# A change to a kernel

A Trainium2 kernel in Tile. Each change is traced through the code before it is run; then its result is given, and at the end why.

## The inputs

From the reference program:

~~~python
D_MODEL = 1024
BATCH = 1
SEQ = 1024
DEPTH = 2
N_HEADS = 16
N_KV_HEADS = 2
HEAD_DIM = 64
GROUP = N_HEADS // N_KV_HEADS
ROT_DIM = HEAD_DIM // 4
ROPE_THETA = 500000.0
WINDOW = 128
BLOCK = 128
CONV_CH = D_MODEL // 2
CONV_WIDTH = 31
D_FF = -(-(8 * D_MODEL) // (3 * 256)) * 256
EPS = 1e-6
Q_W = N_HEADS * HEAD_DIM
KV_W = N_KV_HEADS * HEAD_DIM
IN_W = Q_W + 2 * KV_W + 2 * CONV_CH + 2 * D_MODEL
SPLITS = tuple(int(s) for s in np.cumsum([Q_W, KV_W, KV_W, CONV_CH, CONV_CH, D_MODEL])[:])
kernel_name = "hybrid_swa_sink_conformer_gated"
_drawn_inputs = setup_inputs
def setup_inputs(seed: int = 0) -> dict:
    key = jax.random.key(seed)
    ks = jax.random.split(key, 16)
    f32 = jnp.float32
    def nrm(k, shape, scale):
        return jax.random.normal(k, shape, f32) * scale
    return {
        "x": nrm(ks[0], (BATCH, SEQ, D_MODEL), 1.0),
        "norm_mix": 1.0 + nrm(ks[1], (DEPTH, D_MODEL), 0.02),
        "w_in": nrm(ks[2], (DEPTH, D_MODEL, IN_W), D_MODEL ** -0.5),
        "q_norm": 1.0 + nrm(ks[3], (DEPTH, HEAD_DIM), 0.02),
        "k_norm": 1.0 + nrm(ks[4], (DEPTH, HEAD_DIM), 0.02),
        "sinks": nrm(ks[5], (DEPTH, N_HEADS), 0.5),
        "conv_w": nrm(ks[6], (DEPTH, CONV_WIDTH, CONV_CH), CONV_WIDTH ** -0.5),
        "conv_b": nrm(ks[7], (DEPTH, CONV_CH), 0.02),
        "conv_ln_g": 1.0 + nrm(ks[8], (DEPTH, CONV_CH), 0.02),
        "conv_ln_b": nrm(ks[9], (DEPTH, CONV_CH), 0.02),
        "w_conv_out": nrm(ks[10], (DEPTH, CONV_CH, D_MODEL), CONV_CH ** -0.5),
        "w_out": nrm(ks[11], (DEPTH, D_MODEL, D_MODEL), D_MODEL ** -0.5),
        "norm_ffn": 1.0 + nrm(ks[12], (DEPTH, D_MODEL), 0.02),
        "w_gate_up": nrm(ks[13], (DEPTH, D_MODEL, 2 * D_FF), D_MODEL ** -0.5),
        "w_down": nrm(ks[14], (DEPTH, D_FF, D_MODEL), D_FF ** -0.5),
    }
def setup_inputs(seed=0):
    import zlib
    import numpy as np
    out = dict(_drawn_inputs(seed))
    spreads = {}
    factors = {'norm_mix': 4.544,
     'q_norm': 8.0,
     'k_norm': 8.0,
     'sinks': 28.707,
     'conv_b': 3.132,
     'conv_ln_g': 5.149,
     'conv_ln_b': 5.727,
     'norm_ffn': 2.893}
    for name, (base, spread) in spreads.items():
        noise = np.random.default_rng([zlib.crc32(name.encode()), seed]).standard_normal(out[name].shape)
        drawn = base * np.exp(spread * noise) if base else spread * noise
        out[name] = __import__('jax').numpy.asarray(drawn.astype(out[name].dtype))
    for name, factor in factors.items():
        out[name] = (out[name] * factor).astype(out[name].dtype)
    return out
~~~

## The kernel

This version passes the check below. Parts that the changes do not touch are left out, as marked.

~~~python
import heapq
import itertools
from contextlib import ExitStack
import numpy as np
import concourse.bass as bass
import concourse.tile as tile
from concourse import mybir
from concourse.masks import make_identity
from concourse._compat import with_exitstack
F32 = mybir.dt.float32
F32R = mybir.dt.float32r
U32 = mybir.dt.uint32
AF = mybir.ActivationFunctionType
ALU = mybir.AluOpType
AX = mybir.AxisListType
PSUM = bass.MemoryType.PSUM
DRAM = bass.MemoryType.DRAM
P = 128
T = 1024
D = 1024
DEPTH = 2
KD = D // P
NB = T // P
HD = 64
NH = 16
CC = 4
CW = 31
DFF = 2816
NF = DFF // P
EPS = 1e-6
NEG = -1.0e30
HALF = 512
V_GM = 0
V_GF = 8
V_GQ = 16
V_GK = 17
V_CB = 18
V_LG = 22
V_LB = 26
V_CWT = 30
V_SK = V_CWT + CC * CW
NV = V_SK + NH
W_Q, W_K, W_V, W_U, W_UG, W_GA, W_GB = 0, 8, 9, 10, 14, 18, 26
@with_exitstack
def trunk(ctx, tc, xT, win, wcv, wout, wgu, wdn, vecs, cosT, sinT, outT):
    nc = tc.nc
    def pool(name, bufs=1, space=None, stack=None, side=None):
        kw = dict(name=name, bufs=bufs, reuse_waits="tile")
        if side is not None:
            kw["side"] = side
        if space is not None:
            kw["space"] = space
        if space is DRAM:
            kw.pop("reuse_waits")
        return (stack or ctx).enter_context(tc.tile_pool(**kw))
    cst = pool("cst")
    tp = pool("t")
    sm = pool("sm", 2)
    dp = pool("dp", 1, DRAM)
    hlp = wp = psm = None
    order = ctx.enter_context(tc.manual_schedule(engines=MAN))
    ident = cst.tile([P, P], F32, name="ident")
    make_identity(nc, ident)
    onesD = cst.tile([P, 1], F32, name="onesD")
    nc.gpsimd.memset(onesD, 1.0 / D)
    onesC = cst.tile([P, 1], F32, name="onesC")
    nc.gpsimd.memset(onesC, 1.0 / HALF)
    onesmat = cst.tile([P, P], F32, name="onesmat")
    nc.gpsimd.memset(onesmat, 1.0)
    meanmat = cst.tile([P, P], F32, name="meanmat")
    nc.gpsimd.memset(meanmat, 1.0 / HALF)
    blk1 = cst.tile([P, 2], F32, name="blk1")
# ... lines 73 to 75 left out
    mprev = cst.tile([P, P], F32, name="mprev")
# ... lines 77 to 79 left out
    mneg = cst.tile([P, P], F32, name="mneg")
# ... lines 81 to 83 left out
    mhalf = cst.tile([P, 16], F32, name="mhalf")
    nc.gpsimd.memset(mhalf, -0.5)
    vec = []
    for l in range(DEPTH):
        v = cst.tile([P, NV], F32, name=f"vec{l}")
# ... lines 89 to 103 left out
    def fetch(limit=len(wseq)):
        limit = min(limit, wends[part[0]])
        while given[2] < limit and given[2] <= given[0] + AHEAD + 1:
            src, n = wseq[given[2]]
            raw = wp.tile([P, n], F32, tag="raw", bufs=WRAW, name="raw")
# ... lines 109 to 111 left out
        while given[1] < given[2] and given[1] <= given[0] + AHEAD:
            n = wseq[given[1]][1]
            raw = raws.pop(0)
            wh = wp.tile([P, n], F32R, tag="wh", bufs=WHI, name="wh")
            wl = wp.tile([P, n], F32R, tag="wl", bufs=WLO, name="wl")
# ... lines 117 to 120 left out
    def next_w():
        fetch()
        given[0] += 1
        return ready.pop(0)
    fw = fq = actd = tdn = sdn = None
    pieces = []
    def piece(src, n=HALF, eng=None):
        hi = fw.tile([P, n], F32R, tag="phi", bufs=NPC, name="phi")
        nc.scalar.copy(hi, src)
        lo = fw.tile([P, n], F32R, tag="plo", bufs=NPC, name="plo")
        (eng or nc.gpsimd).tensor_tensor(out=lo, in0=src, in1=hi.bitcast(F32), op=ALU.subtract)
        return hi, lo
    def wraw(src, n=KD * P):
        r = fw.tile([P, n], F32, tag="fraw", bufs=NRAW, name="fraw")
        nc.sync.dma_start(r, src)
        return r
    def fsum():
        return fw.tile([P, HALF], F32, tag="fs", bufs=4, name="fs")
    def stream(l):
# ... lines 140 to 162 left out
        for _, (a, ac), (b, bc) in DOWN:
            for p in range(NG):
                r = fw.tile([P, D], F32, tag="fraw", bufs=NRAW, name="fraw")
# ... lines 166 to 169 left out
    def ahead(n):
        while len(pieces) < n:
            p = next(fstream, None)
            if p is None:
                return
            pieces.append(p)
    def next_p():
        ahead(PAHEAD)
        return pieces.pop(0)
    clock = [0]
    events = []
    serial = itertools.count()
    def at(when, fn):
        heapq.heappush(events, (when, next(serial), fn))
    def after(n, fn):
        at(clock[0] + n, fn)
    busy = set()
    turn = [0]
    def when_free(bank, n, fn):
        def go():
            if bank in busy:
                after(0.25, go)
            else:
                fn()
        after(n, go)
    def tick():
        clock[0] += 1
        while events and events[0][0] <= clock[0]:
            heapq.heappop(events)[2]()
    def flush():
        while events:
            heapq.heappop(events)[2]()
    def mm3(ps, w, wc, x, first, last, ns=(0, 1)):
        wh, wl = w
        xh, xl = x
        for j, (a, b) in enumerate(((wh, xh), (wh, xl), (wl, xh))):
            for n in ns:
                sl = slice(n * HALF, (n + 1) * HALF)
                nc.tensor.matmul(ps[:, sl], a[:, wc], b[:, sl],
                                 start=first and j == 0, stop=last and j == 2)
    def pstile(wide=False):
        turn[0] = (turn[0] + 1) % 3 if wide else 0
        if wide and turn[0] == 2:
            return psm.tile([P, 4, 2 * P], F32, tag="S", bufs=1, name="ps").rearrange("p a b -> p (a b)")
        return psm.tile([P, T], F32, tag="ps", bufs=2, name="ps")
    def ps_pT(name):
        return psm.tile([P, HALF], F32, tag="pT", bufs=1, name=name)
    def ps_o(name):
        return psm.tile([P, HALF], F32, tag="po", bufs=1, name=name)
    def dense(xs, wide=False):
        w = next_w()
        ps = pstile(wide)
        n = len(xs)
        for k in range(n):
            mm3(ps, w, slice(k * P, (k + 1) * P), xs[k], k == 0, k == n - 1)
            if k < n - 1:
                tick()
        return ps
    def t4(name):
        return tp.tile([P, T], F32, tag="t4", bufs=T4, name=name)
    def pair(tag_i):
        h = hlp.tile([P, T], F32R, tag="hl", bufs=16, name=f"h{tag_i}")
        l_ = hlp.tile([P, T], F32R, tag="hl", bufs=16, name=f"l{tag_i}")
        return h, l_
    def split_plain(x, i):
        h, l_ = pair(i)
        nc.scalar.copy(h, x)
        nc.vector.tensor_tensor(out=l_, in0=x, in1=h.bitcast(F32), op=ALU.subtract)
        return h, l_
    def split_g(x, g, i):
        h, l_ = pair(i)
        nc.scalar.activation(h, x, AF.Copy, scale=g)
        nc.vector.scalar_tensor_tensor(out=l_, in0=x, scalar=g, in1=h.bitcast(F32),
                                       op0=ALU.mult, op1=ALU.subtract)
        return h, l_
    def sumsq(acc, x, e, first=False, add=None):
        sq = acc if e == 0 else t4("sq")
        if first:
            nc.gpsimd.tensor_tensor(out=sq, in0=x, in1=x, op=ALU.mult)
        else:
            nc.scalar.activation(sq, x, AF.Square)
        if e > 0:
            (add or nc.gpsimd).tensor_tensor(out=acc, in0=acc, in1=sq, op=ALU.add)
    def tokmean(pss, acc, ones):
        for b in range(NB):
            nc.tensor.matmul(pss[:, b:b + 1], acc[:, b * P:(b + 1) * P], ones, start=True, stop=True)
        return pss[:, 0:NB]
    def rsqrt_eps(pss, out):
        tmp = sm.tile([P, NB], F32, tag="rse", name="rse")
        nc.vector.tensor_scalar(out=tmp, in0=pss, scalar1=1.0, scalar2=EPS, op0=ALU.mult, op1=ALU.add)
        nc.gpsimd.tensor_tensor(out=out, in0=tmp, in1=mhalf[:, 0:NB], op=ALU.pow)
        return tmp
    def diag(r):
        dg = t4("dg")
        nc.vector.tensor_tensor(out=dg.rearrange("p (b c) -> p b c", b=NB),
                                in0=ident.unsqueeze(1).broadcast_to([P, NB, P]),
                                in1=r.unsqueeze(2).broadcast_to([P, NB, P]), op=ALU.mult)
        return dg
    def bcast_half(pb, dg, out, n):
        sl = slice(n * HALF, (n + 1) * HALF)
        nc.tensor.matmul(pb, onesmat, dg[:, sl], start=True, stop=True)
        nc.scalar.copy(out[:, sl], pb)
    xsp = None
    for l in range(DEPTH):
        vl = vec[l]
        def V(c, n=1):
            return vl[:, c:c + n]
# ... lines 277 to 279 left out
        if l == 0:
# ... lines 281 to 283 left out
            wp = pool("w", 1, None, rgt, "right")
            hlp = pool("hl", 1, None, rgt, "right")
            ins = ExitStack()
            ip = pool("ip", 1, None, ins)
            xin = [ip.tile([P, T], F32, name=f"xi{e}") for e in range(KD)]
            with tc.manual_schedule(engines={mybir.EngineType.SP}):
                fetch(1)
                for e in range(KD):
                    nc.sync.dma_start(xin[e], xT[e])
                    if e == 0:
                        fetch(2)
                nc.sync.dma_start(vec[1], vecs[1])
            for e in range(KD):
                x = xin[e]
                xs.append(split_g(x, V(V_GM + e), f"x{e}"))
                sumsq(acc, x, e, True, nc.vector)
            ins.close()
        mix = ExitStack()
        mp = pool("mp", 1, None, mix)
        ct = mp.tile([P, T], F32, name="ct")
        st_ = mp.tile([P, T], F32, name="st_")
        nc.sync.dma_start(ct, cosT)
        nc.sync.dma_start(st_, sinT)
        e64 = mp.tile([P, NB], F32, name="e64")
        R = mp.tile([P, T], F32, name="R")
        lsum = mp.tile([P, T], F32, name="lsum")
        yd = [dp.tile([P, T], F32, name=f"yd{l}_{c}") for c in range(CC)]
        zd = [dp.tile([P, T], F32, name=f"zd{l}_{c}") for c in range(CC)]
        mA = [dp.tile([P, T], F32, name=f"mA{l}_{i}") for i in range(8)]
        sB = [dp.tile([P, T], F32, name=f"sB{l}_{i}") for i in range(8)]
        att = ExitStack()
        ap_ = pool("ap", 1, None, att)
        rot = ap_.tile([P, T], F32, name="rot")
        nc.gpsimd.memset(rot, 0.0)
        def norm_a():
            rtok = sm.tile([P, NB], F32, tag="rtok", name="rtok")
            msx = rsqrt_eps(tokmean(ps_o("pss"), acc, onesD), rtok)
            nc.vector.tensor_scalar(out=e64, in0=msx, scalar1=HD * EPS, scalar2=None, op0=ALU.mult)
            dg = diag(rtok)
            [when_free('pT', 3 + 2 * n, lambda n=n: bcast_half(ps_pT("pb"), dg, R, n)) for n in range(2)]
        def inproj():
            return dense(xs)
        def rope(src):
            for h in range(2):
                o = h * HD
                nc.sync.dma_start(rot[o:o + 8], src[o + 8:o + 16])
                nc.sync.dma_start(rot[o + 8:o + 16], src[o:o + 8])
            nc.gpsimd.tensor_tensor(out=src, in0=src, in1=ct, op=ALU.mult)
            nc.gpsimd.tensor_tensor(out=rot, in0=rot, in1=st_, op=ALU.mult)
        def headnorm(sq, f):
            pss = ps_o("pssh")
            for b in range(NB):
                nc.tensor.matmul(pss[:, 2 * b:2 * b + 2], sq[:, b * P:(b + 1) * P], blk1,
                                 start=True, stop=True)
            ssb = sm.tile([P, NB, 2], F32, tag="ssb", name="ssb")
            nc.vector.tensor_tensor(out=ssb, in0=pss[:, 0:16].rearrange("p (b h) -> p b h", h=2),
                                    in1=e64.unsqueeze(2).broadcast_to([P, NB, 2]), op=ALU.add)
            nc.gpsimd.tensor_tensor(out=f, in0=ssb.rearrange("p b h -> p (b h)"), in1=mhalf, op=ALU.pow)
            return ssb
        def rope_add(src):
            nc.vector.tensor_tensor(out=src, in0=src, in1=rot, op=ALU.add)
        kh = [ap_.tile([P, T], F32R, name=f"kh{h}") for h in range(2)]
        kl = [ap_.tile([P, T], F32R, name=f"kl{h}") for h in range(2)]
        vv = ap_.tile([P, NB, 2, P], F32R, name="vv")
        def keys(ps):
            k32 = t4("k32")
            nc.scalar.activation(k32, ps, AF.Copy, scale=V(V_GK))
            sq = t4("sqh")
            nc.scalar.activation(sq, ps, AF.Square)
            after(1 if l else NA + 0.5, lambda: rope(k32))
            f8 = sm.tile([P, 16], F32, tag="f8", name="f8")
            def norm():
                fk = sm.tile([P, 16], F32, tag="fk", name="fk")
                headnorm(sq, fk)
                nc.vector.tensor_scalar(out=f8, in0=fk, scalar1=8.0, scalar2=None, op0=ALU.mult)
            def turn(g):
                pt = ps_pT("ptk")
                for b in range(4):
                    bb = 4 * g + b
                    nc.tensor.transpose(pt[:, b * P:(b + 1) * P], k32[:, bb * P:(bb + 1) * P], ident)
                kd = t4("kd")
                kdv = kd.rearrange("p (b h) -> p b h", b=8)
                for d in range(2):
                    nc.vector.tensor_tensor(
                        out=kdv[:, :, d * HD:(d + 1) * HD],
                        in0=pt.rearrange("p (b h) -> p b h", b=8),
                        in1=f8[:, 8 * g:8 * g + 8].unsqueeze(2).broadcast_to([P, 8, HD]), op=ALU.mult)
                when_free('po', 3, lambda: back(g, kdv, 0))
                when_free('po', 4, lambda: back(g, kdv, 1))
            def back(g, kdv, h):
                pk = ps_o("pk")
                for b in range(4):
                    nc.tensor.transpose(pk[:, b * P:(b + 1) * P], kdv[:, 2 * b + h, :], ident)
                sl = slice(g * HALF, (g + 1) * HALF)
                nc.scalar.copy(kh[h][:, sl], pk)
                nc.vector.tensor_tensor(out=kl[h][:, sl], in0=pk, in1=kh[h][:, sl].bitcast(F32),
                                        op=ALU.subtract)
# ... lines 381 to 387 left out
            def turn(g):
                pt = ps_pT("ptv")
                for b in range(4):
                    bb = 4 * g + b
                    nc.tensor.transpose(pt[:, b * P:(b + 1) * P], v32[:, bb * P:(bb + 1) * P], ident)
                ptv = pt.rearrange("p (b h d) -> p b h d", b=4, h=2)
                vs = vv[:, 4 * g:4 * g + 4]
                for h in range(2):
                    nc.scalar.copy(vs[:, :, h, 0:HD], ptv[:, :, h, :])
                    nc.vector.tensor_tensor(out=vs[:, :, h, HD:P], in0=ptv[:, :, h, :],
                                            in1=vs[:, :, h, 0:HD].bitcast(F32), op=ALU.subtract)
# ... lines 399 to 402 left out
        def conv_u(c, ps):
            ur = t4("ur")
            nc.vector.tensor_tensor(out=ur, in0=ps, in1=R, op=ALU.mult)
            held_u[c] = ur
        def conv_g(c, ps):
            ug = t4("ug")
            nc.vector.tensor_tensor(out=ug, in0=ps, in1=R, op=ALU.mult)
            nc.scalar.activation(ug, ug, AF.Sigmoid)
            a = ap_.tile([P, T + CW - 1], F32, tag="a", bufs=2, name="a")
            nc.gpsimd.memset(a[:, 0:CW - 1], 0.0)
            nc.gpsimd.tensor_tensor(out=a[:, CW - 1:], in0=held_u.pop(c), in1=ug, op=ALU.mult)
            after(6, lambda: avals.update({c: a}))
        def conv_taps():
            for c in range(CC):
# ... lines 417 to 420 left out
                y = ap_.tile([P, T], F32, tag="y", bufs=1, name="y")
# ... lines 422 to 438 left out
        def tap(when):
            if next(taps):
                conv_done[0] += 1
                when += TS
            else:
                when += 0.5
            if conv_done[0] < CC * CW:
                at(when, lambda: tap(when))
            else:
                when_free('pT', LN1, ln_mean)
        def ln_mean():
            ys = {}
            def load(c):
                ys[c] = ap_.tile([P, T], F32, tag="a", bufs=2, name="y")
                nc.sync.dma_start(ys[c], yd[c])
            def mean(n):
                sl = slice(n * HALF, (n + 1) * HALF)
                pb = ps_pT("pmu")
                nc.tensor.matmul(pb, meanmat, lsum[:, sl], start=True, stop=True)
                nc.scalar.copy(lsum[:, sl], pb)
            def center(c):
                y = ys[c]
                nc.vector.tensor_tensor(out=y, in0=y, in1=lsum, op=ALU.subtract)
                sq = s2 if c == 0 else t4("sq")
                nc.scalar.activation(sq, y, AF.Square)
                nc.sync.dma_start(yd[c], y)
                if c > 0:
                    after(2, lambda: nc.vector.tensor_tensor(out=s2, in0=s2, in1=sq, op=ALU.add))
                if c < 2:
                    load(c + 2)
            def var():
                rln = sm.tile([P, NB], F32, tag="rln", name="rln")
                rsqrt_eps(tokmean(ps_o("pssl"), s2, onesC), rln)
                load(0)
                load(1)
                def spread():
                    dg = diag(rln)
                    for n in range(2):
                        when_free('pT', 1.5 + 2 * n, lambda n=n: bcast_half(ps_pT("pb"), dg, lsum, n))
                after(4, spread)
                for c in range(CC):
                    after(10 + LC[c], lambda c=c: out(c))
            def out(c):
                y = ys[c]
                nc.vector.tensor_tensor(out=y, in0=y, in1=lsum, op=ALU.mult)
                nc.scalar.activation(y, y, AF.Silu, bias=V(V_LB + c), scale=V(V_LG + c))
                nc.sync.dma_start(zd[c], y)
                if c < 2:
                    load(c + 2)
            s2 = ap_.tile([P, T], F32, tag="y", bufs=1, name="s2")
            load(0)
            load(1)
            mean(0)
            when_free('pT', 2, lambda: mean(1))
            for c in range(CC):
                after(4 + LC[c], lambda c=c: center(c))
            when_free('po', 4 + LC[3] + 6, var)
        qready = {}
        def queries(i, ps):
            q32 = t4("q32")
            nc.scalar.activation(q32, ps, AF.Copy, scale=V(V_GQ))
            sq = t4("sqh")
            nc.scalar.activation(sq, ps, AF.Square)
            rope(q32)
            fq = sm.tile([P, 16], F32, tag="fq", bufs=3, name="fq")
            nfq = sm.tile([P, 16], F32, tag="nfq", bufs=3, name="nfq")
            sr = sm.tile([P, NB, 2], F32, tag="sr", bufs=3, name="sr")
            qs = [ap_.tile([P, T], F32R, tag="qs", bufs=QSB, name=f"qs{h}") for h in range(2)]
            def norm():
                ssb = headnorm(sq, fq)
                def finish():
                    nc.vector.tensor_scalar(out=nfq, in0=fq, scalar1=-1.0, scalar2=None, op0=ALU.mult)
                    nc.vector.tensor_tensor(out=sr.rearrange("p b h -> p (b h)"),
                                            in0=ssb.rearrange("p b h -> p (b h)"), in1=fq, op=ALU.mult)
                    nc.vector.tensor_tensor(
                        out=sr, in0=sr,
                        in1=V(V_SK + 2 * i, 2).unsqueeze(1).broadcast_to([P, NB, 2]), op=ALU.mult)
                after(5, finish)
            def split():
                rope_add(q32)
                for h in range(2):
                    hi = slice(h * HD, (h + 1) * HD)
                    lo = slice((1 - h) * HD, (2 - h) * HD)
                    nc.scalar.copy(qs[h][hi], q32[hi])
                for h in range(2):
                    hi = slice(h * HD, (h + 1) * HD)
                    lo = slice((1 - h) * HD, (2 - h) * HD)
                    after(1.5 + h, lambda hi=hi, lo=lo, h=h: nc.vector.tensor_tensor(
                        out=qs[h][lo], in0=q32[hi], in1=qs[h][hi].bitcast(F32), op=ALU.subtract))
            when_free('po', QN, norm)
            after(QSP, split)
            at(clock[0] + QSP + 3.2, lambda: qready.update({i: (fq, nfq, sr, qs)}))
        Av = {}
        def unit_s(i, j):
            fq, nfq, sr, qs = qready[i]
            hk = i // 4
            if j == 0:
                Av[i] = ap_.tile([P, T], F32, tag="A", bufs=AB, name="A")
            S = psm.tile([P, 4, 2 * P], F32, tag="S", bufs=1, name="S")
            for n in range(4):
                b, h = 2 * j + n // 2, n % 2
                qb = qs[h][:, b * P:(b + 1) * P]
                c0 = P if b == 0 else 0
                ks = slice(b * P - P + c0, (b + 1) * P)
                nc.tensor.matmul(S[:, n, c0:], qb, kh[hk][:, ks], start=True, stop=False)
                nc.tensor.matmul(S[:, n, c0:], qb, kl[hk][:, ks], start=False, stop=True)
            sc = ap_.tile([P, 4, P + 1], F32, tag="sc", bufs=SCB, name="sc")
            nc.gpsimd.tensor_copy(sc[:, :, P], sr[:, 2 * j:2 * j + 2].rearrange("p b h -> p (b h)"))
            f0 = 2 if j == 0 else 0
            nc.scalar.copy(sc[:, f0:, 0:P], S[:, f0:, P:])
            den = sm.tile([P, 4], F32, tag="den", bufs=3, name="den")
            def top():
                if j == 0:
                    nc.vector.tensor_tensor(out=sc[:, 0:2, 0:P], in0=S[:, 0:2, P:],
                                            in1=mneg.unsqueeze(1).broadcast_to([P, 2, P]), op=ALU.add)
                nc.vector.copy_predicated(
                    sc[:, f0:, 0:P], mprev.bitcast(U32).unsqueeze(1).broadcast_to([P, 4 - f0, P]),
                    S[:, f0:, 0:P])
                mx = sm.tile([P, 4], F32, tag="mx", name="mx")
                nc.vector.tensor_reduce(out=mx, in_=sc, axis=AX.X, op=ALU.max)
                nm = sm.tile([P, 4], F32, tag="nm", name="nm")
                nc.vector.tensor_tensor(out=nm, in0=mx, in1=nfq[:, 4 * j:4 * j + 4], op=ALU.mult)
                for n in range(4):
                    nc.scalar.activation(sc[:, n], sc[:, n], AF.Exp, bias=nm[:, n:n + 1],
                                         scale=fq[:, 4 * j + n:4 * j + n + 1], accum_out=den[:, n:n + 1])
            def norm():
                ri = sm.tile([P, 4], F32, tag="ri", name="ri")
                nc.vector.reciprocal(ri, den)
                for n in range(4):
                    nc.scalar.activation(sc[:, n, 0:P], sc[:, n, 0:P], AF.Copy, scale=ri[:, n:n + 1])
            after(T1, top)
            after(T2, norm)
            when_free('pT', TD, lambda: unit_t(i, j, sc))
        def unit_t(i, j, sc):
            busy.add('pT')
            pt = ps_pT("pT").rearrange("p (n q) -> p n q", n=4)
            for n in range(4):
                nc.tensor.transpose(pt[:, n], sc[:, n, 0:P], ident)
            ph = ap_.tile([P, 4, P], F32R, tag="ph", bufs=1, name="ph")
            nc.scalar.copy(ph, pt)
            pl = ap_.tile([P, 4, P], F32R, tag="pl", bufs=1, name="pl")
            after(0.6, lambda: masks(i, j, pt, ph, pl))
        def masks(i, j, pt, ph, pl):
            nc.vector.tensor_tensor(out=pl, in0=pt, in1=ph.bitcast(F32), op=ALU.subtract)
            busy.remove('pT')
            own = []
            for k, src in enumerate((ph, pl)):
                mo = ap_.tile([P, 4, P], F32R, tag=f"mo{k}", bufs=1, name="mo")
                nc.gpsimd.affine_select(out=mo, in_=src.bitcast(F32), pattern=[[0, 4], [1, P]],
                                        compare_op=ALU.is_ge, fill=0.0, base=0, channel_multiplier=-1)
                own.append(mo)
                nc.gpsimd.affine_select(out=src, in_=src.bitcast(F32), pattern=[[0, 4], [-1, P]],
                                        compare_op=ALU.is_gt, fill=0.0, base=0, channel_multiplier=1)
            when_free('po', AD - 0.6, lambda: unit_o(i, j, own, (ph, pl)))
        def unit_o(i, j, own, prv):
            hk = i // 4
            A = Av[i]
# ... lines 596 to 607 left out
            sh = sm.tile([P, 2, P], F32, tag="sh", bufs=1, name="sh")
# ... lines 609 to 611 left out
            def add():
                for h in range(2):
                    hs = slice(h * HD, (h + 1) * HD)
                    nc.vector.tensor_tensor(out=av[hs], in0=pov[hs, :, h, :], in1=sh[hs], op=ALU.add)
                busy.remove('po')
                done_o.add((i, j))
            after(1.2, add)
        gheld = {}
        def gate(ps):
            g = t4("g")
            nc.vector.tensor_tensor(out=g, in0=ps, in1=R, op=ALU.mult)
            nc.scalar.activation(g, g, AF.Sigmoid)
            return g
        done_o = set()
        def mul_a(i):
            if (i, 3) not in done_o:
                after(1, lambda: mul_a(i))
                return
            g = gheld.pop(i)
            nc.gpsimd.tensor_tensor(out=g, in0=g, in1=Av.pop(i), op=ALU.mult)
            nc.sync.dma_start(mA[i], g)
        wk, wv = next_w(), next_w()
        psk = pstile()
        psv = psm.tile([P, 4, 2 * P], F32, tag="S", bufs=1, name="psv").rearrange("p a b -> p (a b)")
# ... lines 636 to 650 left out
        def project(j):
            ps = inproj()
            if j < W_K:
                queries(j, ps)
            elif W_U <= j < W_UG:
                conv_u(j - W_U, ps)
            elif W_UG <= j < W_GA:
                conv_g(j - W_UG, ps)
            elif W_GA <= j < W_GB:
                gheld[j - W_GA] = gate(ps)
                mul_a(j - W_GA)
            else:
                nc.sync.dma_start(sB[j - W_GB], gate(ps))
        for idx, j in enumerate(INPROJ[2:-TAIL]):
            if idx == 0:
                after(NV_, lambda: values(psv))
            project(j)
            if idx == 1:
                tap(clock[0] + 2)
            if idx == 2:
                start = clock[0] + S0
                for n in range(32):
                    at(start + SP * n, lambda n=n: unit_s(n // 4, n % 4))
# ... lines 674 to 682 left out
        for c in range(CC):
            z = zp.tile([P, T], F32, tag="z", bufs=4, name="z")
            nc.sync.dma_start(z, zd[c])
            zh = zp.tile([P, T], F32R, name=f"zh{c}")
            nc.scalar.copy(zh, z)
            zl = zp.tile([P, T], F32R, name=f"zl{c}")
            nc.vector.tensor_tensor(out=zl, in0=z, in1=zh.bitcast(F32), op=ALU.subtract)
            zs.append((zh, zl))
        for j in INPROJ[-TAIL:]:
            project(j)
            tick()
        ms = []
        for i in range(8):
            ga = zp.tile([P, T], F32, tag="ga", bufs=3, name="ga")
            nc.sync.dma_start(ga, mA[i])
            gb = zp.tile([P, T], F32, tag="gb", bufs=3, name="gb")
# ... lines 699 to 710 left out
        xacc = [xp.tile([P, T], F32, name=f"xa{e}") for e in range(KD)]
        xsp = [dp.tile([P, T], F32, name=f"xs{l}_{e}") for e in range(KD)]
        actd = [dp.tile([P, T], F32, name=f"act{l}_{f}") for f in range(NF)]
        tdn = [dp.tile([P, T], F32, name=f"td{l}_{f}") for f in range(NF)]
        sdn = [dp.tile([P, D], F32, name=f"sd{l}_{f}") for f in range(NF)]
# ... lines 716 to 728 left out
        def bank(name="b"):
            return fps.tile([P, HALF], F32, tag="b", bufs=8, name=name)
        def prod(ps, a, ai, bh, bl, first, last):
            ah, al = a
            for j, (w, x) in enumerate(((ah, bh), (ah, bl), (al, bh))):
                nc.tensor.matmul(ps, w[:, ai * P:(ai + 1) * P], x, start=first and j == 0,
                                 stop=last and j == 2, skip_group_check=True)
        def prod4(ps, a, b, first, last):
            for k in range(4):
                prod(ps, a, k, b[0][:, k], b[1][:, k], first and k == 0, last and k == 3)
        bp = pool("bp", 1, None, rgt, "right")
        B = {}
        for n in ("11", "21", "22"):
            B[n] = [bp.tile([P, 4, HALF], F32R, name=f"B{n}{w}") for w in "hl"]
# ... lines 743 to 745 left out
        B["12"] = [b12p.tile([P, 4, HALF], F32R, name=f"B12{w}") for w in "hl"]
# ... lines 747 to 759 left out
        R = fp.tile([P, T], F32, name="R")
        def fnorm():
            rtok = sm.tile([P, NB], F32, tag="rtok", name="rtok")
            rsqrt_eps(tokmean(bank("pss"), acc, onesD), rtok)
            dg = diag(rtok)
            for n in range(2):
                after(4 + 2 * n, lambda n=n: bcast_half(bank("pb"), dg, R, n))
# ... lines 767 to 788 left out
        def subs(*ops):
            for o, x, y in ops:
                nc.vector.tensor_tensor(out=o, in0=x, in1=y, op=ALU.subtract)
        def finish(f, g, u, sl=slice(0, T)):
            nc.scalar.activation(g[:, sl], g[:, sl], AF.Silu)
            nc.gpsimd.tensor_tensor(out=g[:, sl], in0=g[:, sl], in1=u[:, sl], op=ALU.mult)
            if sl.stop < T:
                return
            nc.sync.dma_start(actd[f], g)
            if f < NG:
                first.append(g)
                return
            a, b = first.pop(), g
            def late():
                subs((b[:, h1], b[:, h1], a[:, h0]), (b[:, h0], b[:, h1], b[:, h0]))
                nc.sync.dma_start(tdn[f - NG], a)
                nc.sync.dma_start(tdn[f], b)
            after(3, lambda: subs((a[:, h0], a[:, h1], a[:, h0]), (a[:, h1], b[:, h1], a[:, h1])))
            after(4, late)
        def block_sums(p, when):
            lo, up = (fq.tile([P, D], F32, tag=f"dw{k}", bufs=1, name="dw") for k in range(2))
            nc.sync.dma_start(lo, wdn[l, p])
            nc.sync.dma_start(up, wdn[l, p + NG])
            def last():
                subs((up[:, h0], up[:, h0], lo[:, h0]))
                nc.sync.dma_start(sdn[p], lo)
                nc.sync.dma_start(sdn[p + NG], up)
            after(when[0], lambda: nc.vector.tensor_tensor(out=up[:, h1], in0=lo[:, h1], in1=up[:, h1], op=ALU.add))
            after(when[1], lambda: subs((lo[:, h1], lo[:, h0], lo[:, h1])))
            after(when[2], lambda: subs((lo[:, h0], up[:, h1], lo[:, h0])))
            after(when[3], last)
        h0, h1 = slice(0, HALF), slice(HALF, T)
        for n in ("t1", "t2", "t3", "t4"):
            B[n] = [btp.tile([P, 4, HALF], F32R, name=f"B{n}{w}") for w in "hl"]
# ... lines 823 to 843 left out
        fq = pool("fq", 1, None, fst)
        def half(name):
            return fq.tile([P, HALF], F32, tag="c", bufs=4, name=name)
        dve = ExitStack()
        dve.enter_context(tc.manual_schedule(engines={mybir.EngineType.DVE}))
        add = lambda o, x, y, op=ALU.add: nc.vector.tensor_tensor(out=o, in0=x, in1=y, op=op)
# ... lines 850 to 894 left out
        dst = ExitStack()
# ... lines 896 to 898 left out
        if not last:
            wp = pool("w", 1, None, rgt, "right")
            hlp = pool("hl", 1, None, rgt, "right")
            xnx = [dp.tile([P, T], F32, name=f"xn{e}") for e in range(KD)]
# ... lines 903 to 906 left out
        us = [da.tile([P, HALF], F32, name=f"us{e}") for e in range(4)]
        u3 = [da.tile([P, HALF], F32, name=f"u3{e}") for e in range(4)]
        begun = set()
        def half_of(e, n):
            x = da.tile([P, HALF], F32, tag="x", bufs=6, name="x")
            nc.sync.dma_start(x, xsp[e][:, hv[n]])
            return x
# ... lines 914 to 955 left out
        for n, (name, _, _) in enumerate(DOWN):
# ... lines 957 to 978 left out
NG = NF // 2
FORD = [f for p in range(NG) for f in (p, p + NG)]
DOWN = [("p1", (0, (0, 0)), (0, (0, 0))), ("p6", (1, (0, 0)), (1, (1, 1))), ("p2", (0, (1, 0)), (0, (1, 0))),
        ("p7", (1, (0, 1)), (1, (0, 1))), ("p5", (1, (1, 1)), (1, (0, 0))), ("p4", (0, (1, 1)), (1, (1, 0))),
        ("p3", (1, (1, 0)), (0, (1, 1)))]
HALVES = {"p2": (0, 0), "p5": (4, 1), "p4": (4, 0), "p3": (0, 1)}
NCL = 2
NPC = 7
PAHEAD = 5
NRAW = 4
FL = 3
_u = [W_U + c for c in range(CC)]
_ug = [W_UG + c for c in range(CC)]
_ga = [W_GA + i for i in range(8)]
_gb = [W_GB + i for i in range(8)]
INPROJ = [W_K, W_V, _u[0], _ug[0], 0, _u[1], _ug[1], 1, _gb[0], _u[2], 2, _ug[2], _ga[0], 3, _gb[1], _ga[1],
          4, _u[3], _ga[2], 5, _ug[3], _ga[3], 6, _gb[2], _ga[4], 7, _gb[3], _ga[5], _gb[4], _gb[5],
          _ga[6], _ga[7], _gb[6], _gb[7]]
_E = mybir.EngineType
MAN = {_E.PE}
AB = 2
AHEAD = 1
TD, AD = 7.5, 5.5
S0 = 16
SP = 6.0
TAIL = 2
T1, T2, SCB = 2.2, 3.5, 2
QSP = 7
TS = 1.42
LN1 = 7
LC = (0, 2, 7, 9)
NA = 2
NV_ = 7
FN = 6
QN = 5
QSB = 4
WRAW, WHI, WLO, T4 = 2, 3, 2, 4
def _tables():
    inv = (500000.0 ** (-np.arange(0, 16, 2) / 16)).astype(np.float32)
    ang = np.arange(T, dtype=np.float32)[:, None] * inv[None, :]
    c = np.cos(ang.astype(np.float64)).astype(np.float32).T
    s = np.sin(ang.astype(np.float64)).astype(np.float32).T
    ct = np.ones((P, T), np.float32)
    st = np.zeros((P, T), np.float32)
    for o in (0, HD):
        ct[o:o + 8] = c
        ct[o + 8:o + 16] = c
        st[o:o + 8] = -s
        st[o + 8:o + 16] = s
    return ct, st
def _tiles(w, k, n):
    L = w.shape[0]
    return np.ascontiguousarray(
        w.reshape(L, k, P, n, P).transpose(0, 3, 2, 1, 4).reshape(L, n, P, k * P))
def _layout(i):
    i = {k: np.asarray(v) for k, v in i.items()}
    vecs = np.zeros((DEPTH, P, NV), np.float32)
    for l in range(DEPTH):
        v = vecs[l]
        v[:, V_GM:V_GM + 8] = i["norm_mix"][l].reshape(8, P).T
        v[:, V_GF:V_GF + 8] = i["norm_ffn"][l].reshape(8, P).T
        v[:, V_GQ] = np.tile(i["q_norm"][l], 2)
        v[:, V_GK] = np.tile(i["k_norm"][l], 2)
        v[:, V_CB:V_CB + CC] = i["conv_b"][l].reshape(CC, P).T
        v[:, V_LG:V_LG + CC] = i["conv_ln_g"][l].reshape(CC, P).T
        v[:, V_LB:V_LB + CC] = i["conv_ln_b"][l].reshape(CC, P).T
        v[:, V_CWT:V_CWT + CC * CW] = i["conv_w"][l].reshape(CW, CC, P).transpose(2, 1, 0).reshape(P, CC * CW)
        v[:, V_SK:V_SK + NH] = np.broadcast_to(i["sinks"][l][None, :], (P, NH))
    ct, st = _tables()
    return dict(
        xT=np.ascontiguousarray(i["x"][0].T).reshape(KD, P, T),
        win=_tiles(i["w_in"], KD, 34),
        wcv=_tiles(i["w_conv_out"], CC, 8),
        wout=_tiles(i["w_out"], KD, 8),
        wgu=_tiles(i["w_gate_up"], KD, 2 * NF),
        wdn=np.ascontiguousarray(i["w_down"]).reshape(DEPTH, NF, P, D),
        vecs=vecs, cosT=ct, sinT=st,
    )
def kernel(**inputs):
    import concourse.bacc as _bacc
    from concourse.bass_utils import run_bass_kernel_spmd as _run
    nc = _bacc.Bacc("TRN2", target_bir_lowering=False, num_devices=1)
    arrays = _layout(inputs)
    args = {}
    for name, a in arrays.items():
        args[name] = nc.dram_tensor(name, a.shape, F32, kind="ExternalInput").ap()
    args["outT"] = nc.dram_tensor("outT", (KD, P, T), F32, kind="ExternalOutput").ap()
    with tile.TileContext(nc, schedule_with_timeline_sim=True) as tc:
        trunk(tc, **args)
    r = _run(nc, [arrays], core_ids=[0])
    return np.ascontiguousarray(r.results[0]["outT"].reshape(D, T).T).reshape(1, T, D)
~~~

## The check

Each version is built for the chip and then run in the instruction-level simulator with its race detector on. The run must end, and the outputs must be finite and agree with the reference within bounds. A version can fail by a data race, a semaphore race, a deadlock, NaN or inf, wrong values, a read of memory that it has not written, or a refusal by the build. The simulator fills memory that was never written with NaN and refuses most reads of bytes that still belong to an earlier tile. Tile gives a tile its slot at its first write; tiles of one tag take their slots in the order in which the code first writes them, while other ready work may be reordered; a deadlock over slots is found when the kernel is built.

## Change 1, to the kernel above

~~~diff
--- before.py
+++ after.py
@@ -33,16 +33,17 @@
 V_GM = 0
 V_GF = 8
 V_GQ = 16
-V_GK = 17
-V_CB = 18
-V_LG = 22
-V_LB = 26
-V_CWT = 30
+V_GK = 20
+V_CB = 21
+V_LG = 25
+V_LB = 29
+V_CWT = 33
 V_SK = V_CWT + CC * CW
-NV = V_SK + NH
+V_IN = V_SK + NH
+NV = V_IN + 4 * 8
 W_Q, W_K, W_V, W_U, W_UG, W_GA, W_GB = 0, 8, 9, 10, 14, 18, 26
 @with_exitstack
-def trunk(ctx, tc, xT, win, wcv, wout, wgu, wdn, vecs, cosT, sinT, outT):
+def trunk(ctx, tc, xT, win, wcv, wout, wgu, wdn, vecs, cosT, sinT, cosQ, sinQ, outT):
     nc = tc.nc
     def pool(name, bufs=1, space=None, stack=None, side=None):
         kw = dict(name=name, bufs=bufs, reuse_waits="tile")
@@ -300,10 +301,6 @@
             ins.close()
         mix = ExitStack()
         mp = pool("mp", 1, None, mix)
-        ct = mp.tile([P, T], F32, name="ct")
-        st_ = mp.tile([P, T], F32, name="st_")
-        nc.sync.dma_start(ct, cosT)
-        nc.sync.dma_start(st_, sinT)
         e64 = mp.tile([P, NB], F32, name="e64")
         R = mp.tile([P, T], F32, name="R")
         lsum = mp.tile([P, T], F32, name="lsum")
@@ -311,6 +308,8 @@
         zd = [dp.tile([P, T], F32, name=f"zd{l}_{c}") for c in range(CC)]
         mA = [dp.tile([P, T], F32, name=f"mA{l}_{i}") for i in range(8)]
         sB = [dp.tile([P, T], F32, name=f"sB{l}_{i}") for i in range(8)]
+        qr = [dp.tile([2, 2, 8, 8, T], F32, name=f"qr{l}_{g}") for g in range(2)]
+        qn = [dp.tile([2, 3 * P, T], F32, name=f"qn{l}_{g}") for g in range(2)]
         att = ExitStack()
         ap_ = pool("ap", 1, None, att)
         rot = ap_.tile([P, T], F32, name="rot")
@@ -323,23 +322,22 @@
             [when_free('pT', 3 + 2 * n, lambda n=n: bcast_half(ps_pT("pb"), dg, R, n)) for n in range(2)]
         def inproj():
             return dense(xs)
-        def rope(src):
-            for h in range(2):
-                o = h * HD
-                nc.sync.dma_start(rot[o:o + 8], src[o + 8:o + 16])
-                nc.sync.dma_start(rot[o + 8:o + 16], src[o:o + 8])
-            nc.gpsimd.tensor_tensor(out=src, in0=src, in1=ct, op=ALU.mult)
-            nc.gpsimd.tensor_tensor(out=rot, in0=rot, in1=st_, op=ALU.mult)
-        def headnorm(sq, f):
+        def tables(cos, sin):
+            ts = [ap_.tile([P, T], F32, tag="A", bufs=AB, name=n) for n in ("ct", "st_")]
+            nc.sync.dma_start(ts[0], cos)
+            nc.sync.dma_start(ts[1], sin)
+            return ts
+        def rope(src, swaps, ts):
+            for o, i, n in swaps:
+                nc.sync.dma_start(rot[o:o + n], src[i:i + n])
+            nc.gpsimd.tensor_tensor(out=src, in0=src, in1=ts[0], op=ALU.mult)
+            nc.gpsimd.tensor_tensor(out=rot, in0=rot, in1=ts[1], op=ALU.mult)
+        def headnorm(sq, ones, n):
             pss = ps_o("pssh")
             for b in range(NB):
-                nc.tensor.matmul(pss[:, 2 * b:2 * b + 2], sq[:, b * P:(b + 1) * P], blk1,
+                nc.tensor.matmul(pss[:, n * b:n * b + n], sq[:, b * P:(b + 1) * P], ones,
                                  start=True, stop=True)
-            ssb = sm.tile([P, NB, 2], F32, tag="ssb", name="ssb")
-            nc.vector.tensor_tensor(out=ssb, in0=pss[:, 0:16].rearrange("p (b h) -> p b h", h=2),
-                                    in1=e64.unsqueeze(2).broadcast_to([P, NB, 2]), op=ALU.add)
-            nc.gpsimd.tensor_tensor(out=f, in0=ssb.rearrange("p b h -> p (b h)"), in1=mhalf, op=ALU.pow)
-            return ssb
+            return pss[:, 0:n * NB].rearrange("p (b h) -> p b h", h=n)
         def rope_add(src):
             nc.vector.tensor_tensor(out=src, in0=src, in1=rot, op=ALU.add)
         kh = [ap_.tile([P, T], F32R, name=f"kh{h}") for h in range(2)]
@@ -350,11 +348,16 @@
             nc.scalar.activation(k32, ps, AF.Copy, scale=V(V_GK))
             sq = t4("sqh")
             nc.scalar.activation(sq, ps, AF.Square)
-            after(1 if l else NA + 0.5, lambda: rope(k32))
+            ts = tables(cosT, sinT)
+            swaps = [(h * HD + a, h * HD + b, 8) for h in range(2) for a, b in ((0, 8), (8, 0))]
+            after(1 if l else NA + 0.5, lambda: rope(k32, swaps, ts))
             f8 = sm.tile([P, 16], F32, tag="f8", name="f8")
             def norm():
                 fk = sm.tile([P, 16], F32, tag="fk", name="fk")
-                headnorm(sq, fk)
+                ssb = sm.tile([P, NB, 2], F32, tag="ssb", name="ssb")
+                nc.vector.tensor_tensor(out=ssb, in0=headnorm(sq, blk1, 2),
+                                        in1=e64.unsqueeze(2).broadcast_to([P, NB, 2]), op=ALU.add)
+                nc.gpsimd.tensor_tensor(out=fk, in0=ssb.rearrange("p b h -> p (b h)"), in1=mhalf, op=ALU.pow)
                 nc.vector.tensor_scalar(out=f8, in0=fk, scalar1=8.0, scalar2=None, op0=ALU.mult)
             def turn(g):
                 pt = ps_pT("ptk")
@@ -494,40 +497,74 @@
                 after(4 + LC[c], lambda c=c: center(c))
             when_free('po', 4 + LC[3] + 6, var)
         qready = {}
-        def queries(i, ps):
-            q32 = t4("q32")
-            nc.scalar.activation(q32, ps, AF.Copy, scale=V(V_GQ))
+        ssq = {}
+        qtab = []
+        start = [None]
+        def queries(t, ps):
+            g, m = t // 4, t % 4
+            gain = V(V_GQ + m)
+            if t == 0:
+                qtab.extend(tables(cosQ, sinQ))
             sq = t4("sqh")
-            nc.scalar.activation(sq, ps, AF.Square)
-            rope(q32)
+            def store(*x):
+                for w in range(2):
+                    dst = qn[g][w, (m - 1) * P:m * P] if m else qr[g][w].rearrange("s h r t -> (s h r) t")
+                    nc.sync.dma_start(dst, x[w])
+            if m:
+                hi, lo = (ap_.tile([P, T], F32R, tag=f"q{w}", bufs=1, name=f"q{w}") for w in "hl")
+                nc.scalar.activation(hi, ps, AF.Copy, scale=gain)
+                nc.scalar.activation(sq, ps, AF.Square)
+                nc.vector.scalar_tensor_tensor(out=lo, in0=ps, scalar=gain, in1=hi.bitcast(F32),
+                                               op0=ALU.mult, op1=ALU.subtract)
+                store(hi.bitcast(F32), lo.bitcast(F32))
+            else:
+                q32 = t4("q32")
+                nc.scalar.activation(q32, ps, AF.Copy, scale=gain)
+                nc.scalar.activation(sq, ps, AF.Square)
+                rope(q32, [(0, HD, HD), (HD, 0, HD)], qtab)
+                def split():
+                    rope_add(q32)
+                    hi = t4("q0h")
+                    nc.scalar.copy(hi.bitcast(F32R), q32)
+                    after(1.5, lambda: low(hi))
+                def low(hi):
+                    nc.vector.tensor_tensor(out=q32.bitcast(F32R), in0=q32, in1=hi, op=ALU.subtract)
+                    store(hi, q32)
+                after(QSP, split)
+            def norm():
+                pss = headnorm(sq, V(V_IN + 8 * m, 8), 8)
+                if m == 0:
+                    ssq[g] = sm.tile([P, NB, 8], F32, tag="ssq", bufs=2, name="ssq")
+                    base = e64.unsqueeze(2).broadcast_to([P, NB, 8])
+                else:
+                    base = ssq[g]
+                nc.vector.tensor_tensor(out=ssq[g], in0=pss, in1=base, op=ALU.add)
+                for i in ((), (0,), (1,), (2, 3))[m]:
+                    at(max(clock[0] + 1, start[0] + 4 * SP * (4 * g + i - 1)), lambda i=i: factors(g, i))
+            when_free('po', QN, norm)
+        def factors(g, p):
+            i = 4 * g + p
             fq = sm.tile([P, 16], F32, tag="fq", bufs=3, name="fq")
             nfq = sm.tile([P, 16], F32, tag="nfq", bufs=3, name="nfq")
             sr = sm.tile([P, NB, 2], F32, tag="sr", bufs=3, name="sr")
+            own = ssq[g][:, :, 2 * p:2 * p + 2]
+            fv = fq.rearrange("p (b h) -> p b h", h=2)
+            nc.gpsimd.tensor_tensor(out=fv, in0=own, in1=mhalf.rearrange("p (b h) -> p b h", h=2), op=ALU.pow)
             qs = [ap_.tile([P, T], F32R, tag="qs", bufs=QSB, name=f"qs{h}") for h in range(2)]
-            def norm():
-                ssb = headnorm(sq, fq)
-                def finish():
-                    nc.vector.tensor_scalar(out=nfq, in0=fq, scalar1=-1.0, scalar2=None, op0=ALU.mult)
-                    nc.vector.tensor_tensor(out=sr.rearrange("p b h -> p (b h)"),
-                                            in0=ssb.rearrange("p b h -> p (b h)"), in1=fq, op=ALU.mult)
-                    nc.vector.tensor_tensor(
-                        out=sr, in0=sr,
-                        in1=V(V_SK + 2 * i, 2).unsqueeze(1).broadcast_to([P, NB, 2]), op=ALU.mult)
-                after(5, finish)
-            def split():
-                rope_add(q32)
-                for h in range(2):
-                    hi = slice(h * HD, (h + 1) * HD)
-                    lo = slice((1 - h) * HD, (2 - h) * HD)
-                    nc.scalar.copy(qs[h][hi], q32[hi])
-                for h in range(2):
-                    hi = slice(h * HD, (h + 1) * HD)
-                    lo = slice((1 - h) * HD, (2 - h) * HD)
-                    after(1.5 + h, lambda hi=hi, lo=lo, h=h: nc.vector.tensor_tensor(
-                        out=qs[h][lo], in0=q32[hi], in1=qs[h][hi].bitcast(F32), op=ALU.subtract))
-            when_free('po', QN, norm)
-            after(QSP, split)
-            at(clock[0] + QSP + 3.2, lambda: qready.update({i: (fq, nfq, sr, qs)}))
+            for h in range(2):
+                hh = 2 * p + h
+                for w in range(2):
+                    q = qs[h].bitcast(F32)
+                    nc.sync.dma_start(q[w * HD:w * HD + 16], qr[g][w, :, hh])
+                    nc.sync.dma_start(q[w * HD + 16:(w + 1) * HD], qn[g][w, hh * 48:(hh + 1) * 48])
+            def finish():
+                nc.vector.tensor_scalar(out=nfq, in0=fq, scalar1=-1.0, scalar2=None, op0=ALU.mult)
+                nc.vector.tensor_tensor(out=sr, in0=own, in1=fv, op=ALU.mult)
+                nc.vector.tensor_tensor(
+                    out=sr, in0=sr,
+                    in1=V(V_SK + 2 * i, 2).unsqueeze(1).broadcast_to([P, NB, 2]), op=ALU.mult)
+            after(4, finish)
+            at(clock[0] + 5, lambda: qready.update({i: (fq, nfq, sr, qs)}))
         Av = {}
         def unit_s(i, j):
             fq, nfq, sr, qs = qready[i]
@@ -667,10 +704,10 @@
             project(j)
             if idx == 1:
                 tap(clock[0] + 2)
-            if idx == 2:
-                start = clock[0] + S0
+            if j == W_Q + 1:
+                start[0] = clock[0] + S0
                 for n in range(32):
-                    at(start + SP * n, lambda n=n: unit_s(n // 4, n % 4))
+                    at(start[0] + SP * n, lambda n=n: unit_s(n // 4, n % 4))
             tick()
         while events:
             tick()
@@ -991,16 +1028,16 @@
 _ug = [W_UG + c for c in range(CC)]
 _ga = [W_GA + i for i in range(8)]
 _gb = [W_GB + i for i in range(8)]
-INPROJ = [W_K, W_V, _u[0], _ug[0], 0, _u[1], _ug[1], 1, _gb[0], _u[2], 2, _ug[2], _ga[0], 3, _gb[1], _ga[1],
-          4, _u[3], _ga[2], 5, _ug[3], _ga[3], 6, _gb[2], _ga[4], 7, _gb[3], _ga[5], _gb[4], _gb[5],
+INPROJ = [W_K, W_V, _u[0], _ug[0], 0, 4, 1, _u[1], _ug[1], 2, _gb[0], 3, _u[2], _ug[2], _ga[0], 5, _ga[1],
+          _u[3], _ug[3], 6, _ga[2], 7, _gb[1], _ga[3], _gb[2], _ga[4], _gb[3], _gb[4], _ga[5], _gb[5],
           _ga[6], _ga[7], _gb[6], _gb[7]]
 _E = mybir.EngineType
 MAN = {_E.PE}
 AB = 2
 AHEAD = 1
 TD, AD = 7.5, 5.5
-S0 = 16
-SP = 6.0
+S0 = 13
+SP = 5.6
 TAIL = 2
 T1, T2, SCB = 2.2, 3.5, 2
 QSP = 7
@@ -1025,7 +1062,16 @@
         ct[o + 8:o + 16] = c
         st[o:o + 8] = -s
         st[o + 8:o + 16] = s
-    return ct, st
+    cq, sq = np.tile(c, (16, 1)), np.tile(s, (16, 1))
+    sq[:HD] *= -1
+    return ct, st, cq, sq
+def _query_rows():
+    r = np.arange(NH * HD).reshape(2, 8, HD)
+    out = []
+    for g in range(2):
+        out.append(r[g][:, :16].reshape(8, 2, 8).transpose(1, 0, 2).ravel())
+        out.append(r[g][:, 16:].ravel())
+    return np.concatenate(out)
 def _tiles(w, k, n):
     L = w.shape[0]
     return np.ascontiguousarray(
@@ -1033,26 +1079,31 @@
 def _layout(i):
     i = {k: np.asarray(v) for k, v in i.items()}
     vecs = np.zeros((DEPTH, P, NV), np.float32)
+    rows = _query_rows()
     for l in range(DEPTH):
         v = vecs[l]
         v[:, V_GM:V_GM + 8] = i["norm_mix"][l].reshape(8, P).T
         v[:, V_GF:V_GF + 8] = i["norm_ffn"][l].reshape(8, P).T
-        v[:, V_GQ] = np.tile(i["q_norm"][l], 2)
+        for m in range(4):
+            v[:, V_GQ + m] = i["q_norm"][l][rows[m * P:(m + 1) * P] % HD]
+            v[:, V_IN + 8 * m:V_IN + 8 * m + 8] = rows[m * P:(m + 1) * P, None] // HD == np.arange(8)
         v[:, V_GK] = np.tile(i["k_norm"][l], 2)
         v[:, V_CB:V_CB + CC] = i["conv_b"][l].reshape(CC, P).T
         v[:, V_LG:V_LG + CC] = i["conv_ln_g"][l].reshape(CC, P).T
         v[:, V_LB:V_LB + CC] = i["conv_ln_b"][l].reshape(CC, P).T
         v[:, V_CWT:V_CWT + CC * CW] = i["conv_w"][l].reshape(CW, CC, P).transpose(2, 1, 0).reshape(P, CC * CW)
         v[:, V_SK:V_SK + NH] = np.broadcast_to(i["sinks"][l][None, :], (P, NH))
-    ct, st = _tables()
+    ct, st, cq, sq = _tables()
+    win = i["w_in"].copy()
+    win[:, :, :NH * HD] = win[:, :, rows]
     return dict(
         xT=np.ascontiguousarray(i["x"][0].T).reshape(KD, P, T),
-        win=_tiles(i["w_in"], KD, 34),
+        win=_tiles(win, KD, 34),
         wcv=_tiles(i["w_conv_out"], CC, 8),
         wout=_tiles(i["w_out"], KD, 8),
         wgu=_tiles(i["w_gate_up"], KD, 2 * NF),
         wdn=np.ascontiguousarray(i["w_down"]).reshape(DEPTH, NF, P, D),
-        vecs=vecs, cosT=ct, sinT=st,
+        vecs=vecs, cosT=ct, sinT=st, cosQ=cq, sinQ=sq,
     )
 def kernel(**inputs):
     import concourse.bacc as _bacc
~~~

### Trace

1. Diff inventory.
   - Constants: `V_GQ` becomes 4 columns, `V_IN` adds 32, and `NV` grows by 35. `trunk` gains `cosQ`, `sinQ`.
   - `mp` loses `ct` and `st_` (8 KiB). DRAM tiles `qr` and `qn` are added.
   - `rope` takes swaps and tables. `tables` uses tag `A` (2 slots). `headnorm` takes a rhs and a width.
   - `keys`: own tables, inline `ssb`.
   - `queries`: works on permuted tiles, with tags `qh`/`ql`, `q0h` in `t4`, and `ssq`. `factors` fills `qs` by DMA.
   - Schedule: `start[0]`, `INPROJ`, `S0 = 13`, `SP = 5.6`.
   - Host: `_query_rows`, gains, indicators, permuted `win`, tables `cq` and `sq`.

2. Row permutation. `r[g][:, :16].reshape(8, 2, 8).transpose(1, 0, 2)` gives 128 rows ordered (s, h, r). The rest is 8 × 48 = 384 rows, head-major. Each g therefore fills exactly tiles 4g to 4g+3. Gains and indicators use only the g=0 rows; `% HD` is identical for g=1, and `// HD` gives local heads 0..7. Both groups are right.

3. Rotary. Row s·64+h·8+r has table row r, since 16 copies of 8 rows make 128. Swaps `(0, HD, HD), (HD, 0, HD)` exchange the s halves, and `sq[:HD] *= -1` gives x1·c − x2·s. Keys write only rows 0-15 and 64-79 of `rot`; its other rows are still zero from the memset, because keys precede tile 0. Does the shared `rot` survive two adjacent query tiles? With queries(0) at clock 0, `after(QSP, split)` emits `rope_add` at 7, and queries(4) emits its rope at 8. The read comes first in the code, so Tile orders the overwrite after it.

4. Sum of squares. Eight matmuls write columns 8b to 8b+7, 64 of the 512 in `po`. Each has `start=True`; clearing bits keeps data, and no column accumulates, so earlier columns stand. `e64` enters once, at m=0. Pair 0 needs tail rows 0-95 (m=1); pair 1 rows 96-191 (m=1,2); pair 2 rows 192-287 (m=2,3) and pair 3 rows 288-383 (m=3). The tuple `((), (0,), (1,), (2, 3))[m]` matches. The added DVE ops have at most one PSUM input each.

5. Is `start[0]` ever None when read? Only m ≥ 1 reads it. Call C the clock at queries(1); `start[0] = C+13` is set right after `project(1)` returns, and norm runs at C+5 or later. Tile 4's norm has an empty tuple.

6. Is `qready[i]` filled before `unit_s(i, 0)`?
   - i=0: norm C+5, factors C+6, ready C+11; unit at C+13.
   - i=1: tile 2 at C+24, norm due C+29. Unit (0,0): unit_t 21, masks 22, unit_o 27, its `add` queued for 28.2, which pops before 29.0. Norm 29, factors 30, ready 35; the unit is due at 35.4 and fires at 36.
   - i=2: tile 3 at 40, norm due 45. If unit_o(0,3) holds `po` from 44, its `add` is at 45.2 and the retry at 45.25, both on tick 46. Factors 47, ready 52; unit 57.8.
   - i=3: factors 57.8, ready 63; unit 80.2.
   - i=4: tile 5 at 72; factors 80.2; unit 102.6.
   - i=5: tile 6 at 104, norm about 109-110, ready about 116; unit 125.
   - i=6: tile 7 at 120, ready about 132; unit 147.4. i=7: factors 147.4; unit 169.8.
   The tightest gap is i=1, one tick, and it holds.

7. Tag `A`, two slots. Key tables are last read at rope(k32), 2.5 ticks after keys at most; queries(0) comes after two whole projections, 16 ticks. Query tables are last read at queries(4), C−8. Next, Av[2] must get its slot after `mul_a(0)`, issued with ga0 at C+64, yet `unit_s(2,0)` calls `tile()` at C+57.8. Is that a cycle? The slot is taken at first write, no earlier than unit_o(2,0) at about C+72, so the release is issued first. Later pairs of (`unit_o`, release): Av[3] 95 / 80; Av[4] 117 / 112; Av[5] 139 / 136; Av[6] 162 / 152; Av[7] 184 / 176. All hold, the narrowest by 3 ticks.

8. Tag `t4`, four slots. Clock 0: q32, sqh. Clock 5: sqh's last read. Clock 7: q0h. Clock 8: q32' and sqh' join q32 and q0h, four live. Clock 9: `low` and the stores end the first two. Clock 15: q0h'. Clock 16: queries(1) adds only sqh, giving three. A fifth live tile at clock 8 would need a key or value temporary still pending; keys and values start over 16 ticks earlier, but part of `keys` and `values` is left out, so this stays a small open risk. Held gates are short: ga0 at 64 against done(0,3) near 46; only ga7 at 200 waits, until about 204.

9. Other tags. `qs` holds two pairs: factors(2) at 47 follows unit (0,3) at 30, and factors(3) at 57.8 follows unit (1,3) at 52.2. `fq`, `nfq`, `sr` have three slots. `ssq` has two, one per g. For `a`: a(2) is first written at C+56 and a(3) at C+96. By rate, c=0's taps end near C+22 and c=1's near C+66 to C+70; the generator is partly left out, so these are estimates.

10. DRAM round trip. Stores of m ≥ 1 are emitted in `queries`; tile 0's at +9 and tile 4's at C+1. factors(0,0) comes at C+6, so every read follows its write in code, and Tile tracks the DRAM tiles. The Trainium skill's DMA page says queue placement does not order dependent DMAs, only completion semaphores do; Tile inserts those. The loads cover rows w·64 to w·64+15 and w·64+16 to w·64+63, so all 128 rows of `qs` are written. Both heads now put hi in rows 0-63; `kd` is duplicated for d=0,1, so the product sum is unchanged.

11. Legality of the loads. The destination is `[16, T]` and the source `qr[g][w, :, hh]` is `[2, 8, T]`: equal element counts, different rank. The DMA page warns against non-leading dims stepping partitions on the SBUF side; here the split dim is on the DRAM side and the SBUF view steps partitions in dim 0 alone. Whether the builder demands equal ranks is not stated. `bitcast(F32)` on the SBUF side avoids the float32r cast that page reserves for SWDGE. The data was rounded as F32R before storing, so the matmul sees rounded bits. The Trainium skill does not say whether a matmul operand filled by DMA is refused.

12. Space. `mp` drops 8 KiB and `qh`/`ql` add 8 KiB while both pools are open. `ssq` adds 512 B, and the two vecs add 280 B before padding. Growth is small, and no total can be formed.

13. Weighing. Index algebra, event order and slot order all close. The riskiest new access is the load of `qs` from `qr` and `qn`, closed by the stores emitted before `factors` and by the 16+48 row cover. What remains open is builder acceptance of the unequal ranks and of DMA-filled float32r, plus unseen `t4` holders. The forecast is a pass.

Verdict before the run: it passes the check (chance of passing: 75 in 100).

### Result

The version passed the check.

## Why change 1 passed

A near version deadlocked:

~~~text
DeadlockException: Deadlock detected!
Tile a_1774 (needed by I-1775, InstMemset from kernel.py::415) is waiting for a slot of tag 'a' (without tag= or offset=, a tile's tag is its name) of pool 'ap' (bufs=2); all of that tag's slots are held by a_1004, a_574.
Tile qs0_1591 (needed by I-1593, InstDMACopy from kernel.py::557) is waiting for a slot of tag 'qs' of pool 'ap' (bufs=4); all of that tag's slots are held by qs0_1251, qs0_882, qs1_1252, qs1_883.
Tile qh_817 (needed by I-819, InstActivation from kernel.py::515) is waiting for a slot of tag 'qh' (without tag= or offset=, a tile's tag is its name) of pool 'ap' (bufs=1); all of that tag's slots are held by qh_731.
[cut]
~~~

From that version to this one:

~~~diff
--- before.py
+++ after.py
@@ -507,15 +507,15 @@
                 qtab.extend(tables(cosQ, sinQ))
             sq = t4("sqh")
-            hi, lo = (ap_.tile([P, T], F32R, tag=f"q{w}", bufs=1, name=f"q{w}") for w in "hl")
-            def store():
-                for w, x in enumerate((hi, lo)):
+            def store(*x):
+                for w in range(2):
                     dst = qn[g][w, (m - 1) * P:m * P] if m else qr[g][w].rearrange("s h r t -> (s h r) t")
-                    nc.sync.dma_start(dst, x.bitcast(F32))
+                    nc.sync.dma_start(dst, x[w])
             if m:
+                hi, lo = (ap_.tile([P, T], F32R, tag=f"q{w}", bufs=1, name=f"q{w}") for w in "hl")
                 nc.scalar.activation(hi, ps, AF.Copy, scale=gain)
                 nc.scalar.activation(sq, ps, AF.Square)
                 nc.vector.scalar_tensor_tensor(out=lo, in0=ps, scalar=gain, in1=hi.bitcast(F32),
                                                op0=ALU.mult, op1=ALU.subtract)
-                store()
+                store(hi.bitcast(F32), lo.bitcast(F32))
             else:
                 q32 = t4("q32")
@@ -525,9 +525,10 @@
                 def split():
                     rope_add(q32)
-                    nc.scalar.copy(hi, q32)
-                    after(1.5, low)
-                def low():
-                    nc.vector.tensor_tensor(out=lo, in0=q32, in1=hi.bitcast(F32), op=ALU.subtract)
-                    store()
+                    hi = t4("q0h")
+                    nc.scalar.copy(hi.bitcast(F32R), q32)
+                    after(1.5, lambda: low(hi))
+                def low(hi):
+                    nc.vector.tensor_tensor(out=q32.bitcast(F32R), in0=q32, in1=hi, op=ALU.subtract)
+                    store(hi, q32)
                 after(QSP, split)
             def norm():
~~~

The easiest break is slot order between tile 4 and tile 1. Take queries(0) at clock 0. Each projection is 8 ticks, so queries(4) runs at 8, its `split` at 15, queries(1) at 16, and the `low` due at 16.5 on tick 17.

In the near version every tile used `qh` and `ql`, `bufs=1`. Tile 4 first wrote `hi` at 15. Tile 1 asked for `qh` at 16 and wrote `lo` then; tile 4's `lo` came at 17. So tile 1's `hi` waits for tile 4's `low`, which writes a `ql` that must follow tile 1's, itself computed from tile 1's `hi`: a cycle.

The message fits: `qh_817`, an InstActivation from line 515, waits with `qh_731` holding the only slot. By the diff's line numbers, line 515 of the near version is `nc.scalar.activation(hi, ps, AF.Copy, scale=gain)` under `if m:`, so the waiting tile has m ≥ 1, and by the order above the first such wait is tile 1's on tile 4. The output is cut, and the `a` and `qs` waits are likely consequences.

This version keeps `qh`/`ql` under `if m:`, where write, subtraction and store are emitted in one call. Tile 0 and 4 use `hi = t4("q0h")` and subtract in place in `q32`. At 16 the query path holds three of four `t4` slots. The rule, from the stated slot behaviour and the message: same-tag first writes follow code order, and a slot frees only after its holder's last access.

On a chip. No chip run of this version is shown, and a pass in the simulator leaves that open.

The trace in hindsight. Step 8 decided it, placing tile 4's `q0h` and `q32` beside tile 1's `sqh` in four slots. No step asked about `qh`/`ql` order, and step 13 called the DRAM load riskiest.

Step 3, "Keys write only rows 0-15 and 64-79 of `rot`": false. The multiply with `out=rot` writes all 128; the rest stay zero. Step 7, "two whole projections, 16 ticks", is true only as a lower bound; queries(0) claims its tables after the 7 ticks of its own `dense` too, 8+8+7 = 23 ticks past the loop start, so its conclusion stands.

The pass settles that the builder accepts the unequal ranks and, here, the float32r `qs` filled by DMA from the DRAM tiles `qr` and `qn`, that space suffices, and that no hidden `t4` holder deadlocks. Steps 8 and 9 rested partly on left-out `keys`, `values` and `conv_taps`; the `A` first writes rest on `unit_o`.

To carry over. When delayed callbacks share a one-slot tag with code emitted at once, list first writes and last reads by clock, and check that no later user's first write falls between an earlier tile's first write and its last read where that read must wait for the later user.
